# Two-layer transformer encoder with windowed and memory attention and squared-activation MLP

A Trainium2 kernel in Tile, and a series of changes to it. Each change is traced through the code, then its result is given.

The kernel runs two encoder layers on 256 tokens of width 2048, keeping the residual `h` in SBUF. Each fp32 operand is split into a high part by ScalarE and a low part by VectorE, and TensorE sums three products of the parts in PSUM. In the MLP, 64 up products read `hT`, and 60 steps form the down projection from seven-product blocks `p1` to `p7`; eight plain pieces finish blocks 2 and 3. The work is a plan of grains whose loads, lifts and splits are issued a fixed number of grains ahead, while `later` and `past` place side work among them. Tile draws the semaphores and passes the slots of each tag, such as the one slot of `wide` or the two of `uh`, `ul` and `U`, from tile to tile.

## The inputs

The reference program's inputs, by name, type and shape:

~~~text
x: float32 [1, 256, 2048]
mem: float32 [1, 256, 2048]
mem_norm: float32 [2048]
attn_norm: float32 [2, 2048]
mlp_norm: float32 [2, 2048]
a_w_in: float32 [1, 2048, 5120]
a_rpb: float32 [1, 12, 15, 31]
b_w_in: float32 [1, 2048, 3072]
b_q_norm: float32 [1, 128]
b_k_norm: float32 [1, 128]
w_mem_kv: float32 [2, 2048, 1024]
w_o: float32 [2, 2048, 2048]
w_up: float32 [2, 2048, 8192]
w_down: float32 [2, 8192, 2048]
final_norm: float32 [2048]
~~~

## The kernel

This version passes the check below. Parts that the changes do not touch are left out, as marked.

~~~python
import math
from contextlib import ExitStack, nullcontext
import numpy as np
import concourse.bass as bass
import concourse.tile as tile
from concourse import mybir
from concourse._compat import with_exitstack
F32 = mybir.dt.float32
F32R = mybir.dt.float32r
BF16 = mybir.dt.bfloat16
AF = mybir.ActivationFunctionType
ALU = mybir.AluOpType
AX = mybir.AxisListType
P = 128
D = 2048
SEQ = 256
NT = SEQ // P
KT = D // P
DFF = 8192
HD = 128
NH = 12
NKV = 4
NMH = 4
GRID_W = 64
WIN_H, WIN_W = 8, 16
ROWS = SEQ // GRID_W
THETA = 10000.0
EPS = 1e-6
SCALE = HD**-0.5
CH = 2048
HALF = CH // 2
FIRST_CHUNKS = 3
UPS = DFF // P
LEAD = 6
RUNS = ((1, 4), (0, 8), (1, 8), (0, 8), (1, 8), (0, 8), (1, 8), (0, 8))
STEPPED = [sum(n for x, n in RUNS if x == q) for q in range(2)]
REST = (0, 1, 2, 3)
LEFT = REST[2:]
LIFT_TWO = 54
GUARD = 3
MOVING_AT = 160
LAST_AT = 224
LAST_COPY_AT = 32
U_AT = 96
STILL_AT = 64
ENTRY_AT = 192
LONGER = {"hi": 128, "lo": 128}
COPY_AT = 384
MASKED = -1e30
C_COS = 0
C_SIN = C_COS + NT * HD
C_QN = C_SIN + NT * HD
C_KN = C_QN + HD
C_END = C_KN + HD
XW = KT * SEQ
GAINS = 5 * KT
G_MEM, G_A0, G_A1, G_M0, G_M1 = range(5)
NEAR = 160
STEP = SEQ - NEAR
class Work:
    def __init__(self, kind, src, acts, first, begins, last, start, done):
        self.kind, self.src, self.acts = kind, src, acts
        self.first, self.begins, self.last, self.start, self.done = first, begins, last, start, done
        self.early = self.behind = self.last_block = False
class Shifted:
    def __init__(self, room):
        self.room = room
    def __getitem__(self, key):
        _, k, s = key
        at = k * 512 + (s.start or 0)
        if k == KT - 1:
            at = k * 512 + (0 if s.start else SEQ + LAST_AT // 4)
        return self.room[:, at : at + SEQ]
class Plain:
    def __init__(self, shifted, last):
        self.shifted, self.last = shifted, last
    def __getitem__(self, key):
        _, k, s = key
        return self.shifted[key] if s.start or k < KT - 1 else self.last
class Near:
    def __init__(self, x):
        self.x = x
    def part(self, n):
        return self.x[:, n * SEQ : (n + 1) * SEQ]
    def out(self, ps):
        return ps
class Far:
    def __init__(self, x, head):
        self.x, self.head = x, head
    def part(self, n):
        return self.x[:, n, :, self.head, :]
    def out(self, ps):
        return ps.rearrange("p (c j) -> p c j", j=32)
class Entered:
    def __init__(self, room):
        self.rest = room[:, STILL_AT // 4 :][:, : HALF - P]
        self.first = room[:, (STILL_AT + ENTRY_AT) // 4 + HALF - P :][:, :P]
    def __getitem__(self, key):
        s = key[1]
        return self.rest[:, s.start - P : s.stop - P] if s.start else self.first
class Joined:
    def __init__(self, first, second):
        self.first, self.second = first, second
    def __getitem__(self, key):
        s = key[1]
        return self.second[:, s.start - HALF : s.stop - HALF] if s.start >= HALF else self.first[:, s]
class Grain:
    def __init__(self, run, after=None, load=None, pre=None, prep=None, ahead=(8, 5, 3), lift=None):
        self.run, self.after, self.stages = run, after, (load, lift, pre, prep)
        self.ahead = ahead[0], 8, *ahead[1:]
@with_exitstack
def encoder_kernel(ctx: ExitStack, tc: tile.TileContext, t: dict, out: bass.AP):
    nc = tc.nc
    pools = {}
    def opened(name, side="left", space=None, bufs=1):
        kw = {"space": space} if space else {}
        manager = tc.tile_pool(name=name, bufs=bufs, side=side, reuse_waits="tile", **kw)
        pools[name] = manager, manager.__enter__()
        return pools[name][1]
    def closed(*names):
        for name in names:
            pools.pop(name)[0].__exit__(None, None, None)
    const = opened("const")
    keep = opened("keep")
    small = opened("small", bufs=3)
    dram = opened("dram", space=bass.MemoryType.DRAM)
    class at:
        pass
    def open_sums(layer=1, banks=4):
# ... lines 130 to 132 left out
    def open_ring():
        at.ring = opened("ring")
        at.cat = opened("cat")
        for pool in (at.ring, at.cat):
            pool.tile([P, 64], F32, tag="pad", name="pad")
    def open_work():
        at.work = opened("work", side="right", bufs=2)
    open_sums(banks=2)
    open_ring()
    open_work()
    first = const.tile([P, GAINS + NT * D], F32, name="first")
    gains, mem0 = first[:, :GAINS], first[:, GAINS:]
    h = mem0.rearrange("p (a b) -> p a b", a=NT)
    raws = [at.ring.tile([P, CH], F32, tag="raw", bufs=3, name=f"raw{c}") for c in range(FIRST_CHUNKS)]
    def load_mem(j):
        s = slice(GAINS + j * 512 if j else 0, GAINS + (j + 1) * 512)
        nc.sync.dma_start(first[:, s], t["mem_rest"][j - 1] if j else t["mem_first"])
    for q in range(4):
        s = slice(q * 512, (q + 1) * 512)
        load_mem(2 * q)
        for c in range(FIRST_CHUNKS):
# ... lines 154 to 157 left out
    for c, src in ((FIRST_CHUNKS, t["w_km0"][3]), (FIRST_CHUNKS + 1, t["w_vm0"][0])):
        soon[c] = at.work.tile([P, CH], F32, tag="l4", name="raw_l4")
        for part in (slice(0, HALF), slice(HALF, CH)) if c == FIRST_CHUNKS else (slice(0, CH),):
            nc.sync.dma_start(soon[c][:, part], src[:, part])
    ident = const.tile([P, P], F32, name="ident")
    ones = const.tile([P, P], F32, name="ones")
    nc.gpsimd.memset(ones, 1.0)
    mhalf = const.tile([P, 8], F32, name="mhalf")
    nc.gpsimd.memset(mhalf, -0.5)
    warm = const.tile([P, 1], F32, name="warm")
    nc.scalar.activation(warm, mhalf[:, :1], AF.Exp)
    idle = at.att.tile([P, P], F32, tag="att", bufs=at.banks, name="idle")
    for _ in range(10):
        nc.tensor.matmul(idle, ones, ones, start=True, stop=True)
    def gain(which, k):
        return gains[:, which * KT + k : which * KT + k + 1]
# ... lines 174 to 178 left out
    def halves_of(w):
        tiles = {}
        def load():
            tiles["raw"] = loaded(w.src, "U")
# ... lines 183 to 188 left out
        def prep(hf):
            if hf == 0:
                n = plan.index(w)
                if n in soon:
                    tiles["raw"] = soon.pop(n)
                else:
                    tiles["raw"] = at.ring.tile([P, CH], F32, tag="raw", bufs=3, name="raw")
                    box["load"] = nc.sync.dma_start(tiles["raw"], w.src)
            src = tiles["raw"][:, hf * HALF : (hf + 1) * HALF]
            if w.behind and hf == 1:
                tiles[hf] = new_half(w.kind)
                past(lambda: box.update(behind=split(*tiles[hf], src)),
                     box["cat" if w.last_block else "pT", NH - 2])
            elif plan[plan.index(w) - 1].last_block:
                tiles[hf] = new_half(w.kind)
                past(lambda: split(*tiles[hf], src), (box["added"], box["added"]) if hf else box["cat", NH - 1])
            elif w.behind and w.last_block and box["layer"]:
                tiles[hf] = new_half(w.kind)
                last = box["scaled", 2 * 4 + 1]
                past(lambda: split(*tiles[hf], src), (last, last))
            elif w.kind == "S" and hf == 0 and plan[plan.index(w) - 1].kind == "M":
                tiles[hf] = entered_half(src)
            else:
                tiles[hf] = new_half(w.kind)
                box["weights"] = split(*tiles[hf], src)
        def run(hf):
            if hf == 0:
                w.start(w)
            hi, lo = tiles.pop(hf)
            if w.kind == "S":
                s_products(w, hf * (KT // 2), KT // 2, hi, lo)
            else:
                if w.behind and w.last_block:
                    late_products(w, hf, hi, lo)
                    return
                if w.behind and hf == 1:
                    for i in range(NT):
                        m_products(w, w.first + 2, 1, i, hi, lo, False, False)
                    def rest():
                        for i in range(NT):
                            box["late"] = m_products(w, w.first + 3, 1, i, hi[:, 512:], lo[:, 512:], False, True)
                        w.done(w)
                    box["rest_of"] = rest
                    return
                for i in range(NT):
                    box["late"] = m_products(w, w.first + 2 * hf, 2, i, hi, lo, w.begins and hf == 0,
                                             w.last and hf == 1)
        def after():
            if w.last and not (w.behind and not w.last_block):
                w.done(w)
            if w.early == "last":
                to_work()
# ... lines 241 to 263 left out
    def new_half(kind):
        s = slice(STILL_AT // 4, STILL_AT // 4 + HALF) if kind == "S" else slice(0, HALF)
        return tuple(at.ring.tile([P, HALF + n], F32R, tag=x, bufs=4, name=x)[:, s] for x, n in LONGER.items())
    def entered_half(src):
        hi = at.ring.tile([P, HALF + LONGER["hi"]], F32R, tag="hi", bufs=4, name="hi")[:, STILL_AT // 4 :][:, :HALF]
        lo = Entered(at.ring.tile([P, HALF + LONGER["lo"]], F32R, tag="lo", bufs=4, name="lo"))
# ... lines 270 to 274 left out
    def later(n, fn, *args):
        pending.append((state["tick"] + n, fn, args))
# ... lines 277 to 298 left out
    def s_products(w, k0, nk, hi, lo):
        products(w.ps, w.acts(), k0, nk, hi, lo)
# ... lines 301 to 315 left out
    def begin():
        box["memT"] = at.cat.tile([P, KT, 512], F32R, tag="cat", name="memT")
        tiles = {}
        for w in plan[:FIRST_CHUNKS]:
            w.start(w)
        for q in range(4):
            s = slice(q % 2 * 512, q % 2 * 512 + 512)
            def memory(k):
                return split_pair(box["memT"], mem0[:, k * SEQ : (k + 1) * SEQ], G_MEM, k)
            def weights(c):
                if q % 2 == 0:
                    tiles[c] = new_half("S")
                return split(*(x[:, s] for x in tiles[c]), raws[c][:, q * 512 : (q + 1) * 512])
            for fn, n in ((memory, 4 * q), (memory, 4 * q + 1), (weights, 0), (memory, 4 * q + 2), (memory, 4 * q + 3),
                          (weights, 1), (weights, 2)):
                for ins in fn(n):
                    if q == 0:
                        pin(ins)
            for c, w in enumerate(plan[:FIRST_CHUNKS]):
                s = slice(q % 2 * 512, q % 2 * 512 + 512)
                s_products(w, 4 * q, 4, *(x[:, s] for x in tiles[c]))
        for w in plan[:FIRST_CHUNKS]:
            w.done(w)
# ... lines 339 to 361 left out
    def add_s(src, acts, done, place=None):
        def start(w):
            if place != 1:
                box["ps_s"] = at.acc.tile([P, 512], F32, tag="acc", name="ps_s")
            w.ps = box["ps_s"][:, (place or 0) * SEQ :][:, :SEQ]
        plan.append(Work("S", src, acts, 0, True, True, start, done))
    def add_m(srcs, acts, done, banks=None):
        add_ms([(srcs, done)], acts, [(0, c) for c in range(len(srcs))], banks)
    def parts_of(name):
        return lambda k, i: tuple(box[name][:, k, b * SEQ + i * P : b * SEQ + (i + 1) * P] for b in range(2))
    def add_ms(blocks, acts, order, banks=None):
        ps = {}
        for n, (b, c) in enumerate(order):
            begins = all(o[0] != b for o in order[:n])
            def start(w, b=b, begins=begins):
                if begins:
                    both = two_banks("ps_m") if banks else None
                    ps[b] = [both[:, i] if banks else at.acc.tile([P, 512], F32, tag="acc", name="ps_m")
# ... lines 380 to 382 left out
            plan.append(Work("M", blocks[b][0][c], acts, c * 4, begins, last, start, blocks[b][1]))
    def split(dst_hi, dst_lo, src):
        first = nc.scalar.activation(dst_hi, src, AF.Copy)
        return first, nc.vector.tensor_tensor(dst_lo, src, dst_hi.bitcast(F32), op=ALU.subtract)
    def rstd_of(ss, n, name):
        w = ss.shape[-1]
        v = small.tile([P, w], F32, tag="rs_v", name=f"{name}_v")
        nc.vector.tensor_scalar(v, ss, 1.0 / n, EPS, op0=ALU.mult, op1=ALU.add)
        r = small.tile([P, w], F32, tag="rs_r", name=f"{name}_r")
        nc.gpsimd.tensor_tensor(r, v, mhalf[:, :w], op=ALU.pow)
        return r
    def transposed(dst, src, ks, which):
        for a in range(0, len(ks), 2):
            pt = at.att.tile([P, 2, SEQ], F32, tag="att", bufs=at.banks, name="pt_n")
# ... lines 397 to 410 left out
    def along_free(r, res):
        blocks = at.work.tile([P, 4, NT, 32], F32, tag="sc", bufs=3, name="r_t")
# ... lines 413 to 417 left out
    def summed(ps, name, row, factor=1.0):
        s = at.work.tile([P, SEQ], F32, tag="sum_s", name=f"{name}_s")
        nc.vector.scalar_tensor_tensor(s, ps, factor, row, op0=ALU.mult, op1=ALU.mult)
        return s
    def softmaxed(sc, src):
        n = sc.shape[-1]
        nm = small.tile([P, NT], F32, tag="nm", name="nm")
        sm = small.tile([P, NT], F32, tag="sm", name="sm")
# ... lines 426 to 429 left out
        rs = small.tile([P, NT], F32, tag="rs", name="rs")
# ... lines 431 to 433 left out
    def two_banks(name):
        return at.att.tile([P, NT, 512], F32, tag="two", bufs=1, name=name)
    def attend_near(qT, kT, bias):
# ... lines 437 to 445 left out
        room = at.work.tile([P, NT * SEQ], F32, tag="sc", bufs=3, name="sc")
# ... lines 447 to 452 left out
    def attend(qT, kT, bias=None):
# ... lines 454 to 456 left out
        sc_ps = at.att.tile([P, NT, SEQ], F32, tag="att", bufs=at.banks, name="sc_ps")
# ... lines 458 to 465 left out
        sc = at.work.tile([P, NT, SEQ], F32, tag="sc", bufs=3, name="sc")
        softmaxed(sc, sc_ps)
        return sc
    def attend2(sc):
        pt = at.att.tile([P, NT, SEQ], F32, tag="att", bufs=at.banks, name="pt_a")
# ... lines 471 to 474 left out
        pT = at.work.tile([P, 2, NT, SEQ], F32R, tag="pT", bufs=2 + box["layer"], name="pT")
        return pT, split(pT[:, 0], pT[:, 1], pt)
    def far_blocks(src, room):
        blocks = room[0].rearrange("p (b t k j) -> p b t k j", b=4, t=NT, k=4)
        raw = room[1].rearrange("p (t a k j) -> p t a k j", t=NT, a=4, k=4)
# ... lines 480 to 486 left out
    def arrived(dst, raw, k0, which):
        for n in range(4):
            split_pair(dst, raw[:, :, :, n], which, k0 + n, by_quarters=True)
    def turned_near(room):
        blocks = at.work.tile([P, NT * SEQ], F32, tag="sc", bufs=3, name="sc_t")
# ... lines 492 to 496 left out
        pT = at.work.tile([P, 2, NT * SEQ], F32R, tag="pT", bufs=2 + box["layer"], name="pT_t")
# ... lines 498 to 506 left out
    def turned(sc):
        if len(sc.shape) == 2:
            return turned_near(sc)
        blocks = at.work.tile([P, 4, NT, NT, 32], F32, tag="sc", bufs=3, name="sc_t")
# ... lines 511 to 513 left out
        pT = at.work.tile([P, 2, 4, NT, NT * 32], F32R, tag="pT", bufs=2 + box["layer"], name="pT_t")
# ... lines 515 to 522 left out
    def attend3(pT, v, head, cat):
        av = at.att.tile([P, 512], F32, tag="att", bufs=at.banks, name="av")
# ... lines 525 to 541 left out
        if near:
            src = at.work.tile([P, SEQ], F32, tag="sum_s", name="av_s")
# ... lines 544 to 574 left out
    ssq = [keep.tile([P, NT, 4], F32, name=f"ssq{i}") for i in range(4)]
    def get(name):
        return lambda: box[name]
    def wide(name, at=0):
        room = keep.tile([P, KT * 512 + P], F32R, tag="wide", name=name)
        return room[:, at // 4 : at // 4 + KT * 512].rearrange("p (a b) -> p a b", b=512)
    def shifted(name):
        return Shifted(keep.tile([P, KT * 512 + P], F32R, tag="wide", name=name))
    def keys(name):
        return at.work.tile([P, NMH, 512], F32R, tag="keys", bufs=1, name=name)
    def values(tag, name, bufs=None):
        return at.work.tile([P, 2, NT, 512], F32R, tag=tag, bufs=bufs, name=name)
    def head_of(v, hd):
        return lambda part, kt: v[:, part, kt, hd * HD : (hd + 1) * HD]
# ... lines 589 to 594 left out
    mem_k = dram.tile([P, NMH, 512], F32, name="mem_k")
    mem_v = dram.tile([P, NT, 2, 512], F32, name="mem_v")
    def km_done(layer, hd):
# ... lines 598 to 602 left out
        def put(w):
# ... lines 604 to 608 left out
            else:
                k = at.work.tile([P, 512], F32R, tag="b_y2", name="km_w")
# ... lines 611 to 613 left out
    def vm_done(layer):
        def f(w):
# ... lines 616 to 619 left out
            for i in range(NT):
                v = at.work.tile([P, 2, 512], F32R, tag="pT", name="vm_w")
# ... lines 622 to 627 left out
        def load():
            with tc.issue_after(box["load"].ins):
                nc.sync.dma_start(box["km"].bitcast(F32), mem_k)
                for i in range(NT):
                    nc.sync.dma_start(box["vm"][:, :, i, :].bitcast(F32), mem_v[:, i])
# ... lines 633 to 637 left out
    mem_sq = at.work.tile([P, 512], F32, tag="b_o", bufs=3, name="mem_sq")
    def mem_squares(j):
# ... lines 640 to 642 left out
        else:
            y = at.work.tile([P, 512], F32, tag="b_y", name="mem_y")
            pin(nc.scalar.activation(y, m, AF.Square))
            nc.vector.tensor_tensor(mem_sq, mem_sq, y, op=ALU.add)
    def mem_stats():
        pt = at.att.tile([P, 512], F32, tag="att", bufs=at.banks, name="pt_m")
# ... lines 649 to 651 left out
        box["mem_col"] = keep.tile([P, NT], F32, name="mem_col")
        nc.vector.tensor_copy(box["mem_col"], rstd_of(pt[:, :NT], D, "mem"))
        box["mem_row"] = at.work.tile([P, SEQ], F32, tag="mem_row", bufs=1, name="mem_row")
        along_free(box["mem_col"], box["mem_row"])
    def x_load():
# ... lines 657 to 659 left out
        for a in range(2):
            y = at.work.tile([P, 8, SEQ], F32, tag="l4", name="xT")
            pin(nc.sync.dma_start(y.rearrange("p a b -> p (a b)"), t["xT"][:, a * XW // 2 : (a + 1) * XW // 2]))
            box["xT"].append(y)
    def x_stats():
        ss = small.tile([P, NT], F32, tag="ss0", name="x_ss")
        for i in range(NT):
            for b in range(4):
                sq = at.work.tile([P, 512], F32, tag="b_y", name="sq")
                nc.scalar.activation(sq, h[:, i, b * 512 : (b + 1) * 512], AF.Square, accum_out=ssq[0][:, i, b : b + 1])
        nc.vector.tensor_reduce(ss, ssq[0], axis=AX.X, op=ALU.add)
        box["x_col"] = keep.tile([P, NT], F32, name="x_col")
        nc.vector.tensor_copy(box["x_col"], rstd_of(ss, D, "x"))
        box["x_row"] = at.work.tile([P, SEQ], F32, tag="x_row", bufs=1, name="x_row")
# ... lines 674 to 681 left out
    GH = 4
# ... lines 683 to 687 left out
    def a_q_done(hd):
        def f(w):
            q = at.work.tile([P, 512], F32R, tag="b_y", name="qT")
# ... lines 691 to 694 left out
    def a_k_done(hd):
        def f(w):
            k = at.work.tile([P, 512], F32R, tag="b_y2", name="kT")
            s = summed(w.ps, "k", box["x_row"])
            split(k[:, :SEQ], k[:, SEQ:], s)
            b = at.work.tile([P, (ROWS + 2) * GRID_W], F32, tag="b_o", bufs=3, name="bias")
# ... lines 701 to 703 left out
    def a_qm_done(hd):
        def f(w):
            if hd == 0:
                box["cat"] = at.cat.tile([P, KT, 512], F32R, tag="cat", name="cat0")
            q = at.work.tile([P, 512], F32R, tag="b_y", name="qmT")
# ... lines 709 to 719 left out
    def sum_squares(which, i, nb):
        sq = at.side.tile([P, 512], BF16, tag="junk", bufs=1, name="sq")
        nc.scalar.activation(sq, h[:, i, nb * 512 : (nb + 1) * 512], AF.Square,
                             accum_out=ssq[which][:, i, nb : nb + 1])
    def mean_square(which, n, name):
        s = small.tile([P, NT], F32, tag="ss0", name="ss_t")
        nc.vector.tensor_reduce(s, ssq[which][:, :, :n], axis=AX.X, op=ALU.add)
        v = keep.tile([P, NT], F32, tag=name, name=name)
# ... lines 728 to 733 left out
    def o_done(layer, nb):
        which = 2 * layer
        def guard():
            box["near"] = mean_square(which, GUARD, "near")
            box["scale"] = keep.tile([P, NT], F32, tag="scale", name="scale")
            nc.gpsimd.tensor_tensor(box["scale"], box["near"], mhalf[:, :NT], op=ALU.pow)
            box["hT"] = shifted(f"hT{layer}")
        def begun():
            y = at.side.tile([P, NT, 512], F32, tag="T", bufs=2, name="h_s")
# ... lines 743 to 745 left out
        def scaled(b):
            if b < 2:
                box["room", b] = at.side.tile([P, 2, 1024], F32, tag="b", bufs=3, name="h_t")
                y = box["room", b][:, 0]
            else:
                y = at.side.tile([P, 1024], F32, tag="T", bufs=2, name="h_s")
            for i in range(NT):
                nc.scalar.activation(y[:, i * 512 : (i + 1) * 512], h[:, i, b * 512 : (b + 1) * 512], AF.Copy,
                                     scale=box["scale"][:, i : i + 1])
            box["raw", b] = far_blocks(lambda i: y[:, i * 512 : (i + 1) * 512], (box["room", b % 2][:, 1], y))
        def landed(b):
            arrived(box["hT"], box["raw", b], b * 4, (G_M0, G_M1)[layer])
        def inv():
            v = mean_square(which, 4, "full")
            box["inv"] = keep.tile([P, NT], F32, tag="inv", name="inv")
            nc.vector.reciprocal(v, v)
            nc.vector.tensor_tensor(box["inv"], v, box["near"], op=ALU.mult)
            box["ninv"] = keep.tile([P, NT], F32, tag="ninv", name="ninv")
            nc.vector.tensor_scalar(box["ninv"], box["inv"], -1.0, None, op0=ALU.mult)
        def f(w):
            if nb == 0:
                closed("work")
                at.side = opened("side", side="right")
            def add():
                for i in range(NT):
                    hs = h[:, i, nb * 512 : (nb + 1) * 512]
                    added = nc.vector.tensor_tensor(hs, w.ps[i], hs, op=ALU.add)
                if nb == 0:
                    box["added"] = added
# ... lines 775 to 785 left out
            if nb == 3:
# ... lines 787 to 790 left out
                box["ready"] = transposed(box["hT"], lambda i, k: y[:, i, k % 4 * P : (k % 4 + 1) * P],
                                          list(range(12, KT)), (G_M0, G_M1)[layer])
                later(8, past, add)
                later(10, past, squares)
                later(12, past, inv)
        return f
    def add_o(layer):
        first, second, third, late = 3, 0, 1, 2
        for n in (0, 2):
            if n:
                order = [(b, c) for b in range(2) for c in range(4)]
            else:
                order = [(b, c) for b in range(2) for c in (first, second)]
                order += [(b, c) for c in (third, late) for b in range(2)]
            add_ms([([t[f"w_o{layer}"][nb * 4 + c] for c in range(4)], o_done(layer, nb)) for nb in (n, n + 1)],
                   parts_of("cat"), order)
            if layer and n == 0:
                plan[-1].behind = plan[-2].behind = plan[-1].last_block = True
    FIRST = ("p3", 6, 0), ("p1", 0, 1), ("p2", 2, 2)
    SECOND = ("p7", 4, 0), ("p6", 5, 1), ("p4", 1, 2), ("p5", 3, 3)
    def side_pair(place):
        s = slice(place // 4, place // 4 + HALF)
        return tuple(at.side.tile([P, HALF + 64], F32R, tag=n, bufs=2, name=n)[:, s] for n in ("uh", "ul"))
    def half_of_side(raw, hf, place=0):
        tiles = side_pair(place)
        box.setdefault("splits", []).append(split(*tiles, raw[:, hf * HALF : (hf + 1) * HALF]))
        return tiles
    def loaded(src, tag):
        raw = at.side.tile([P, CH], F32, tag=tag, bufs=3 if tag == "b" else 2, name=f"raw_{tag}")
        nc.sync.dma_start(raw, src)
        return raw
    def up_grains(layer, m):
        own = {}
        lead = m < LEAD
        def load():
            own["raw"] = loaded(t[f"w_up{layer}"][m], "U")
        def prep(hf):
            with tc.issue_after(box["summed"].ins) if m in (1, 2) else nullcontext():
                prepared(hf)
        def prepared(hf):
            half = 2 * m + hf
            if lead and (half in (2, 4) or half > 4 and half % 3 == 2):
                if half < 5:
                    room = at.side.tile([P, 2, HALF], F32R, tag="b", bufs=3, name="u_b")
                    own[hf] = room[:, 0], room[:, 1]
                else:
                    s = slice(U_AT // 4, U_AT // 4 + HALF)
                    own[hf] = tuple(at.mlp.tile([P, CH], F32R, tag=x, name=f"u_{x}")[:, s] for x in ("th", "tl"))
                box["splits"].append(split(*own[hf], own["raw"][:, hf * HALF : (hf + 1) * HALF]))
            else:
                own[hf] = half_of_side(own["raw"], hf)
            if not lead and hf == 0:
                room = at.side.tile([P, 256], F32R, tag="junk", bufs=1, name="u_0")
                own["first"] = room[:, COPY_AT // 4 :][:, :P]
                nc.scalar.activation(own["first"], own["raw"][:, :P], AF.Copy)
        def run(hf):
            if m == hf == 0:
                closed("cat", "ring")
                at.mlp = opened("mlp")
                box["z"] = [at.mlp.tile([P, 4, 512], F32, tag=f"z{q}", name=f"z{q}") for q in range(2)]
                box["z_set"] = set()
                last = at.mlp.tile([P, 14 * P], F32R, tag="a", bufs=6, name="hT_l")[:, LAST_COPY_AT // 4 :][:, :SEQ]
                nc.scalar.activation(last, box["hT"][:, KT - 1, :SEQ].bitcast(F32), AF.Copy)
                box["hT0"] = Plain(box["hT"], last)
            if hf == 0:
                if lead:
                    own["ps"] = at.acc.tile([P, 512], F32, tag="acc", name="ps_u")[:, :SEQ]
                else:
                    own["ps"] = sum_of("up")[:, :SEQ]
            with tc.issue_after(box["late"].ins) if m == hf == 0 else nullcontext():
                products(own["ps"], box["hT0" if lead else "hT"], hf * (KT // 2), KT // 2, *own.pop(hf),
                         keep_order=not lead, first=own.pop("first", None))
        def after():
            squared(layer, m, own["ps"])
# ... lines 865 to 867 left out
    def squared(layer, m, ps):
        e = m % 2
        if e == 0:
            box["c"] = at.mlp.tile([P, 8, P], F32, tag="c", bufs=2, name="c")
# ... lines 872 to 878 left out
        if pair >= max(STEPPED):
            a = at.mlp.tile([P, 2, 4, P], F32R, tag="a", bufs=6, name="a_p")
            split(a[:, 0], a[:, 1], c[:, :4])
        else:
            nc.vector.tensor_tensor(c[:, 4, :], c[:, 0, :], c[:, 2, :], op=ALU.subtract)
            nc.vector.tensor_tensor(c[:, 5:7, :], c[:, 0:8:4, :], c[:, None, 1, :].to_broadcast([P, 2, P]), op=ALU.add)
            box["made"] = nc.vector.tensor_tensor(c[:, 7, :], c[:, 3, :], c[:, 6, :], op=ALU.subtract)
            a = at.mlp.tile([P, 2, 7, P], F32R, tag="a", bufs=6, name="a_s")
            split(a[:, 0], a[:, 1], c[:, 1:])
            if pair >= min(STEPPED):
                n = pair - min(STEPPED)
                if n == 0:
                    box["a_0"] = at.mlp.tile([P, max(STEPPED) - min(STEPPED), 2, P], F32R, tag="a", bufs=6, name="a_0")
                split(box["a_0"][:, n, 0], box["a_0"][:, n, 1], c[:, 0])
        box["a", pair] = a
        if m == UPS - 1 and layer == 1:
            later(2, load_gf)
    def left_of(k, i):
        pair, block = min(STEPPED) + k // 2, k % 2 * 2 + i
        a = box["a", pair]
        if pair < max(STEPPED):
            if block == 0:
                return tuple(box["a_0"][:, pair - min(STEPPED), b, :] for b in range(2))
            block -= 1
        return tuple(a[:, b, block, :] for b in range(2))
    def down_grains(layer, n, begins, ends, sooner):
        q, j = STEPS[n]
        own = {}
        alone = n - (UPS - LEAD)
        def load():
            own["b"] = at.side.tile([P, 4, 512], F32, tag="b", bufs=3, name="b")
            nc.sync.dma_start(own["b"].rearrange("p a b -> p (a b)"),
                              t[f"w_pair{layer}"][j * 2 + q])
        def behind(fn, far=4):
            return (lambda: past(fn, box["splits"][-far])) if n < 2 else fn
        def lift():
            b, s = own["b"], at.side.tile([P, 4, 512], F32, tag="T", bufs=2, name="t")
# ... lines 916 to 929 left out
        def prep_first():
            src = own["b"].rearrange("p a b -> p (a b)")[:, : 3 * 512]
            if alone == 1:
                parts = [side_pair(0) for _ in range(2)]
                for tiles, s in zip(parts, (slice(0, HALF), slice(HALF, 3 * 512))):
                    split(*(x[:, : s.stop - s.start] for x in tiles), src[:, s])
                own["first"] = tuple(Joined(*x) for x in zip(*parts))
                return
            own["first"] = tuple(at.mlp.tile([P, 3 * 512], F32R, tag=x, name=x) for x in ("bh", "bl"))
            split(*own["first"], src)
        def prep_second():
            if alone == 0:
                own["second"] = tuple(at.side.tile([P, CH], F32R, tag="U", bufs=2, name=x) for x in ("eh", "el"))
            else:
                own["second"] = tuple(at.mlp.tile([P, CH], F32R, tag=x, name=x) for x in ("th", "tl"))
            with tc.issue_after(box["relu"].ins) if n == 0 else nullcontext():
                split(*own["second"], own["t"].rearrange("p a b -> p (a b)"))
        def run(which, products):
            if n == 0 and which == "first":
                open_strassen(layer)
            hi, lo = own.pop(which)
            a = box["a", j]
            for name, ai, bi in products:
                if begins:
                    sum_of(name)
                ps, s = box["ps"][name], slice(bi * 512, (bi + 1) * 512)
                ins = nc.tensor.matmul(ps, a[:, 0, ai, :], hi[:, s], start=begins, stop=False)
                pin(ins)
                nc.tensor.matmul(ps, a[:, 0, ai, :], lo[:, s], start=False, stop=False)
                nc.tensor.matmul(ps, a[:, 1, ai, :], hi[:, s], start=False, stop=ends)
        def after(products):
            if ends:
                for name, _, _ in products:
                    taken(q, name)
        def after_second():
# ... lines 965 to 967 left out
            if ends and j == STEPPED[q] - 1:
                folded(q, 0.5 if n == len(STEPS) - 1 else 3)
                if n == len(STEPS) - 1:
                    for nb in (0, 1):
                        later(3 + 2 * nb, down_done(layer, nb), None)
        return [Grain(lambda: run("first", FIRST), lambda: after(FIRST), load, behind(pre), behind(prep_first, 4 if n else 1),
                      (12, 8, 4) if sooner else (12, 5, 4), behind(lift)),
                Grain(lambda: run("second", SECOND), after_second, None, None, behind(prep_second), SOONER)]
    def open_strassen(layer):
        closed(*[x for x in reversed(list(pools)) if x in ("ps_acc", "ps_att")])
        at.sums = opened("ps_sums", space=bass.MemoryType.PSUM)
        first = ["p3", "up", "p1", "p2"]
        second = ["p5"] + [x[0] for x in SECOND[:3]]
        box["ps"], box["unused"] = {}, set()
        for x in first + second if layer else second + first:
            box["ps"][x] = at.sums.tile([P, 512], F32, tag=x, name="ps_u" if x == "up" else x)
            box["unused"].add(x)
    def sum_of(name):
        if name in box["unused"]:
            box["unused"].remove(name)
        else:
            box["ps"][name] = at.sums.tile([P, 512], F32, tag=name, name="ps_u" if name == "up" else name)
        return box["ps"][name]
    def columns_of(i, q, b):
        return h[:, i, q * 1024 + b * 512 : q * 1024 + (b + 1) * 512]
    def add_scaled(hs, src, factor):
        nc.vector.scalar_tensor_tensor(hs, src, factor, hs, op0=ALU.mult, op1=ALU.add)
# ... lines 995 to 1005 left out
    DIRECT = {"p2": (1, 0), "p3": (1, 1), "p4": (0, 0)}
    SHARED = ("p1", "p5", "p6", "p7")
    def folded(q, gap):
        z1, z5, z6, z7 = (box["z"][q][:, n, :] for n in range(4))
        inv, ninv = box["inv"], box["ninv"]
        def add(d, x, y, op=ALU.add):
            return lambda: nc.vector.tensor_tensor(d, x, y, op=op)
        def out(i, b, z, factor):
            return lambda: add_scaled(columns_of(i, q, b), z, factor[:, i : i + 1])
        for n, fn in enumerate((out(1, 0, z1, inv), add(z6, z6, z1, ALU.subtract), add(z7, z6, z7, ALU.subtract),
                                out(0, 0, z7, inv), add(z6, z6, z5, ALU.subtract), out(1, 1, z6, inv),
                                add(z7, z7, z5, ALU.subtract),
                                out(0, 1, z7, ninv))):
            later(1 + int(gap * n), lambda fn=fn: past(fn, box["splits"][-2]))
    def plain_grains(layer, nb, at_chunk):
        last = layer == 1 and nb == REST[-1]
        w = Work("M", None, left_of, 0, True, True, None, finish if last else down_done(layer, nb))
        nc_ = len(chunks_left(nb))
        own = {}
        def load(c):
            own[c] = loaded(t[f"w_plain{layer}"][at_chunk + c], "b")
        def prep(c, hf):
            room = "buut"[(at_chunk + c) % 2 * 2 + hf]
            if room == "u":
                own[c, hf] = half_of_side(own[c], hf, MOVING_AT)
            else:
                own[c, hf] = tuple(at.mlp.tile([P, HALF], F32R, tag=room + x, name=f"{x}_p") for x in "hl")
                box["rest"] = split(*own[c, hf], own[c][:, hf * HALF : (hf + 1) * HALF])
        PIECES = [(c, hf, (2 - nc_ + c) * 4 + hf * 2, 2) for c in range(nc_) for hf in range(2)]
        def begin():
            if nb == LEFT[0]:
                closed("ps_sums")
                open_sums(layer)
            w.ps = [at.acc.tile([P, 512], F32, tag="acc", name="ps_m") for _ in range(NT)]
            if last:
                w.ps.append(at.acc.tile([P, 512], F32, tag="acc", name="ps_m"))
        def run(n):
            if last:
                return
            c, hf, k0, nk = PIECES[n]
            if n == 0:
                begin()
            for i in range(NT):
                m_products(w, k0, nk, i, *own[c, hf], n == 0, n == len(PIECES) - 1)
        def after():
            if not last:
                w.done(w)
                return
            begin()
            for i, bank, part in ((0, 0, (0, 512)), (1, 1, (0, 256)), (1, 2, (256, 512))):
                for n, (c, hf, k0, nk) in enumerate(PIECES):
                    m_products(w, k0, nk, i, *own[c, hf], n == 0, n == len(PIECES) - 1, keep_order=True, part=part,
                               bank=bank)
                w.done(w, i, bank, *part)
        return [Grain(lambda n=n: run(n), after if n == len(PIECES) - 1 else None,
                      (lambda c=c: load(c)) if hf == 0 else None, None, lambda c=c, hf=hf: prep(c, hf), SOON)
                for n, (c, hf, _, _) in enumerate(PIECES)]
    SOON, SOONER = (8, 5, 4), (8, 8, 4)
    STEPS = steps_of_runs()
    def add_mlp(layer):
        for m in range(LEAD):
            plan.extend(up_grains(layer, m))
        for n, (q, _) in enumerate(STEPS):
            begins = n == 0 or STEPS[n - 1][0] != q
            ends = n == len(STEPS) - 1 or STEPS[n + 1][0] != q
            up = up_grains(layer, LEAD + n) if LEAD + n < UPS else []
            down = down_grains(layer, n, begins, ends, n >= len(STEPS) - 5)
            plan.extend((down[0], *up, down[1]))
        c = 0
        for nb in LEFT:
            plan.extend(plain_grains(layer, nb, c))
            c += len(chunks_left(nb))
    def load_gf():
        box["gf"] = keep.tile([P, D], F32, tag="wide", name="gf")
        nc.sync.dma_start(box["gf"], bass.AP(tensor=t["gf"].tensor, offset=t["gf"].offset, ap=[[0, P], [1, D]]))
    def times_gf(nb):
        s = slice(nb * 512, (nb + 1) * 512)
        for i in range(NT):
            nc.vector.tensor_tensor(h[:, i, s], h[:, i, s], box["gf"][:, s], op=ALU.mult)
    def down_done(layer, nb):
        def f(w):
            if w:
                for i in range(NT):
                    add_scaled(h[:, i, nb * 512 : (nb + 1) * 512], w.ps[i], box["inv"][:, i : i + 1])
            for i in range(NT):
                sum_squares(2 * layer + 1, i, nb)
            if layer == 1:
                later(1, times_gf, nb)
                return
            n = REST.index(nb)
            if n == 0:
                box["nT"] = wide("nT1", 480)
            def turn():
                if n == 1:
                    both = at.mlp.tile([P, 2, 1024], F32, tag=f"z{1 - RUNS[-1][0]}", name="n_z")
                    room = both[:, 0], both[:, 1]
                else:
                    room = [at.side.tile([P, 1024], F32, tag="T", bufs=2, name="n_t") for _ in range(2)]
                box["raw", nb] = far_blocks(lambda i: h[:, i, nb * 512 : (nb + 1) * 512], room)
            def come():
                arrived(box["nT"], box["raw", nb], nb * 4, G_A1)
            if n < 2:
                later(1, turn)
                later(3, come)
            elif n == 2:
                later(2, lambda: past(turn, box["rest"]))
                later(7, lambda: past(come, box["early", 1]))
            else:
                later(2, lambda: past(turn, box["early", 0]))
                later(5, lambda: past(come, box["weights"]))
                closed("mlp")
                open_ring()
                def norm():
                    box["rstd"] = keep.tile([P, NT], F32, name="rstd1")
                    v = mean_square(1, 4, "full")
                    nc.gpsimd.tensor_tensor(box["rstd"], v, mhalf[:, :NT], op=ALU.pow)
                later(2, norm)
        return f
    def finish(w, i, bank, begin, end):
        def mean(src, before):
            m = small.tile([P, 1], F32, tag="rs_v", name="fin_v")
            nc.vector.scalar_tensor_tensor(m, src, 1.0 / D, before, op0=ALU.mult, op1=ALU.add)
            return m
        x, y = D - 512 + begin, D - 512 + end
        hs = h[:, i, x:y]
        nc.vector.scalar_tensor_tensor(hs, w.ps[bank][:, begin:end], box["inv"][:, i : i + 1], hs,
                                       op0=ALU.mult, op1=ALU.add)
        if begin:
            m = small.tile([P, 1], F32, tag="rs_v", name="fin_v")
            sq = at.side.tile([P, 3, 512], F32, tag="T", bufs=2, name="sq_t")[:, 0, : end - begin]
            nc.vector.tensor_tensor_reduce(sq, hs, hs, 1.0 / D, box["mean"], ALU.mult, ALU.add, m)
        else:
            q = small.tile([P, 1], F32, tag="ss0", name="ss_f")
            sq = at.side.tile([P, 512], BF16, tag="junk", bufs=1, name="sq")
            nc.scalar.activation(sq[:, begin:end], hs, AF.Square, accum_out=q)
        if begin == 0:
            s = small.tile([P, 1], F32, tag="rs_r", name="ss_t")
            nc.vector.tensor_reduce(s, ssq[3][:, i, :3], axis=AX.X, op=ALU.add)
            v = small.tile([P, 1], F32, tag="rs_v", name="fin_v")
# ... lines 1145 to 1150 left out
        r = small.tile([P, 1], F32, tag="rs_r", name="fin_r")
# ... lines 1152 to 1160 left out
    def rope_tables(name, c, factor=1.0):
        cst = box["cst"]
        g = cst[:, c : c + HD]
        cg = at.work.tile([P, NT, HD], F32, tag="cos", bufs=1, name=f"cos_{name}")
        sg = at.work.tile([P, NT, HD], F32, tag="sin", bufs=1, name=f"sin_{name}")
# ... lines 1166 to 1175 left out
    def rope_load():
        box["cst"] = at.work.tile([P, C_END], F32, tag="l4", name="cst")
        pin(nc.sync.dma_start(box["cst"], t["cst"]))
        later(4, rope_tables, "k", C_KN)
    def heads_T(src, nh, dst):
        for a in range(0, nh, 2):
            pt = at.att.tile([P, 2, SEQ], F32, tag="att", bufs=at.banks, name="pt_h")
# ... lines 1183 to 1187 left out
    def room_of_head(name):
        return at.work.tile([P, 1024], F32, tag="pT", bufs=3, name=name)
    def keys_far(src, dst):
        far_blocks(lambda i: src[i], (room_of_head("h_b"), dst[:, 1].bitcast(F32).rearrange("p c k j -> p (c k j)")))
# ... lines 1192 to 1194 left out
    def queries_far(src):
        box["q_raw"] = far_blocks(lambda i: src[i], (room_of_head("h_b"), room_of_head("h_r")))
# ... lines 1197 to 1199 left out
    def queries_aside(src):
        raws = []
        for i in range(NT):
            blocks, raw = (at.work.tile([P, 512], F32, tag=x, name=f"{x}_h") for x in ("b_y2", "b_y"))
# ... lines 1204 to 1215 left out
    def normed_heads(w, wait=False):
# ... lines 1217 to 1228 left out
        for i in range(NT):
            y2 = at.work.tile([P, 4, HD], F32, tag="b_y2", name="b_y2")
            ss = small.tile([P, 4], F32, tag="b_ss", name="b_ss")
# ... lines 1232 to 1236 left out
            y = at.work.tile([P, 4, HD], F32, tag="b_y", name="b_y")
            for j in range(4):
                nc.scalar.activation(y[:, j, :], w.ps[i][:, j * HD : (j + 1) * HD], AF.Copy, scale=r[:, j : j + 1])
            o = at.work.tile([P, 4, HD], F32, tag="b_o", bufs=2, name="b_o")
# ... lines 1241 to 1247 left out
    def b_k_done(w):
        outs = normed_heads(w)
        box["kT"] = at.work.tile([P, 2, NT * 4, NKV, 32], F32R, tag="keys", bufs=1, name="kT1")
# ... lines 1251 to 1256 left out
    def b_q_done(blk):
        def f(w):
            outs = normed_heads(w, blk == 2)
            qT = at.work.tile([P, 4, 512], F32R, tag="l4", name="qT1")
# ... lines 1261 to 1277 left out
    def b_qm_done(w):
        outs = []
        rs = small.tile([P, NT], F32, tag="mx", name="qm_s")
        nc.vector.tensor_scalar(rs, box["rstd"], SCALE, None, op0=ALU.mult)
        for i in range(NT):
            y = at.work.tile([P, 4, HD], F32, tag="b_y", name="b_ym").rearrange("p a b -> p (a b)")
            nc.scalar.activation(y, w.ps[i], AF.Copy, scale=rs[:, i : i + 1])
            outs.append(y)
        qT = at.work.tile([P, 4, 512], F32R, tag="l4", name="qmT1")
        box["cat"] = at.cat.tile([P, KT, 512], F32R, tag="cat", name="cat1")
# ... lines 1288 to 1291 left out
    def blocks(nb):
        return [t["w_b"][nb * 4 + c] for c in range(4)]
# ... lines 1294 to 1327 left out
def chunks_left(nb):
    return range((STEPPED[nb // 2] - min(STEPPED)) // 2, (DFF // P // 2 - min(STEPPED)) // 2)
def s_chunks(w):
    n = w.shape[1] // P
    return np.ascontiguousarray(w.reshape(KT, P, n, P).transpose(2, 1, 0, 3)).reshape(n, P, CH)
# ... lines 1333 to 1344 left out
def by_feature(x):
    return np.ascontiguousarray(x.T.reshape(KT, P, SEQ).transpose(1, 0, 2)).reshape(P, XW)
def by_blocks(x):
    return np.ascontiguousarray(x.reshape(P, -1, 512).transpose(1, 0, 2))
def columns(v):
    return np.ascontiguousarray(v.reshape(KT, P).T)
# ... lines 1351 to 1364 left out
def by_column():
    return np.arange(SEQ).reshape(ROWS, GRID_W).T.reshape(-1)
# ... lines 1367 to 1375 left out
def kernel(**inputs):
# ... lines 1377 to 1383 left out
    def by_tile(x):
        return x.reshape(NT, P, HD).transpose(1, 0, 2).reshape(P, NT * HD)
# ... lines 1386 to 1415 left out
    t = {
        n: nc.dram_tensor(f"in_{n}", v.shape, mybir.dt.from_np(v.dtype), kind="ExternalInput").ap()
        for n, v in arrays.items()
    }
    out = nc.dram_tensor("out_0", (SEQ, D), F32, kind="ExternalOutput").ap()
# ... lines 1421 to 1425 left out
~~~

## The check

Each version is built for the chip and then run in the instruction-level simulator with its race detector on. The run must end, and the outputs must be finite and agree with the reference within bounds. A version can fail by a data race (a PSUM bank conflict among them), a semaphore race, a deadlock, NaN or inf, wrong values, a read of memory that it has not written, or a refusal by the build. The simulator fills memory that was never written with NaN and refuses most reads of bytes that still belong to an earlier tile. Tile gives a tile its slot at its first write; tiles of one tag take their slots in the order in which the code first writes them, while other ready work may be reordered; a deadlock over slots is found when the kernel is built.

## Change 1, to the kernel above

~~~diff
--- before.py
+++ after.py
@@ -1025,11 +1025,10 @@
         def load(c):
             own[c] = loaded(t[f"w_plain{layer}"][at_chunk + c], "b")
         def prep(c, hf):
-            room = "buut"[(at_chunk + c) % 2 * 2 + hf]
-            if room == "u":
+            if (at_chunk + c) % 2 == 0:
                 own[c, hf] = half_of_side(own[c], hf, MOVING_AT)
             else:
-                own[c, hf] = tuple(at.mlp.tile([P, HALF], F32R, tag=room + x, name=f"{x}_p") for x in "hl")
+                own[c, hf] = tuple(at.mlp.tile([P, HALF], F32R, tag="bt"[hf] + x, name=f"{x}_p") for x in "hl")
                 box["rest"] = split(*own[c, hf], own[c][:, hf * HALF : (hf + 1) * HALF])
         PIECES = [(c, hf, (2 - nc_ + c) * 4 + hf * 2, 2) for c in range(nc_) for hf in range(2)]
         def begin():
~~~

The change puts both halves of even plain chunks in `uh`/`ul` and the halves of odd chunks in `bh`/`bl` and `th`/`tl`. Two things are to be checked: whether the two `uh`/`ul` slots pass from the last step's `Joined` operands to the even halves without a circular wait, and whether the instructions held behind `box["splits"]` and `box["rest"]` still have an order that can complete.

With step 59's first grain called i, the eight plain pieces stand at i+2 to i+9, each split four grains ahead. The `uh`/`ul` order becomes the two `Joined` pairs, chunk 0's halves, then chunk 2's. Chunk 0 takes the slots freed by the nine `FIRST` matmuls of grain i, which read no plain half; chunk 2 takes chunk 0's after grains i+2 and i+3. `bh`/`bl` pass from step 58, and `th`/`tl` from step 59, to chunks 1 and 3. Layer 1's block 3 multiplies only in `after` and holds two `u`, one `b` and one `t` half: exactly the slots there are. No wait turns back.

`folded` fires one to four ticks after grain i+1, behind `box["splits"][-2]`, a split of chunk 0 or 2. Chunk 2's split waits on chunk 0's products, and those use no `box["z"]`, which `folded` works on.

`down_done(0, 2)` uses `box["rest"]` two ticks after i+5. Chunk 3's second half, due at i+5, has set it; its split waits on grain i+5's products, not on `turn`. Both chains end.

Verdict: it passes the check.

Result: the version passed the check.

## Change 2, on top of change 1

~~~diff
--- before.py
+++ after.py
@@ -1023,7 +1023,7 @@
         nc_ = len(chunks_left(nb))
         own = {}
         def load(c):
-            own[c] = loaded(t[f"w_plain{layer}"][at_chunk + c], "b")
+            own[c] = loaded(t[f"w_plain{layer}"][at_chunk + c], "Ub"[(at_chunk + c) % 2])
         def prep(c, hf):
             if (at_chunk + c) % 2 == 0:
                 own[c, hf] = half_of_side(own[c], hf, MOVING_AT)
~~~

The change loads even plain chunks into tag `U` and leaves odd ones in tag `b`. Two things are to be checked: whether the first writes of the `U` tiles, with `eh` and `el` among them, come in an order in which each slot can be released, and whether the even chunk's splits into `uh`/`ul` can run without waiting on products that need `eh` and `el`.

Call step 58's second grain p; step 59's grains are p+1 and p+2, and chunk 0's first half is p+3. `SOON` loads chunk 0 eight grains ahead, at p-5. `SOONER` splits into `eh` and `el` four ahead, at p-4. In tag `U`, with `bufs=2`, chunk 0's raw tile is thus written before `eh`. These two fill both slots once the raws of m = 62 and 63 have left, and `el` must wait. `eh` leaves only after grain p's products, which also read `el`, so `el` needs chunk 0's slot.

Chunk 0's raw tile leaves after both its halves are split into `uh`/`ul`. Step 59's two `side_pair` tiles, due at p-3, come before chunk 0's first half, due at p-1, and hold both slots of `uh`.

Those pairs leave after grain p+1's `FIRST` matmuls, which `run` issues and fixes with `pin(ins)` after grain p's. Grain p waits on `el`. The circle is `el`, chunk 0's raw tile, the `uh` pairs, grain p+1, grain p, `el`: a deadlock in layer 0's build.

Verdict: it deadlocks.

Result: the version deadlocked.

~~~text
DeadlockException: Deadlock detected!
Tile el_11134 (needed by I-11136, InstTensorTensor from kernel.py::386) is waiting for a slot of tag 'U' of pool 'side' (bufs=2); all of that tag's slots are held by eh_11133, raw_U_11102.
Tile uh_11208 (needed by I-11210, InstActivation from kernel.py::385) is waiting for a slot of tag 'uh' (without tag= or offset=, a tile's tag is its name) of pool 'side' (bufs=2); all of that tag's slots are held by uh_11173, uh_11175.
Tile h_p_11344 (needed by I-11346, InstActivation from kernel.py::385) is waiting for a slot of tag 'bh' of pool 'mlp' (bufs=1); all of that tag's slots are held by h_p_11242.
Tile h_p_11264 (needed by I-11266, InstActivation from kernel.py::385) is waiting for a slot of tag 'th' of pool 'mlp' (bufs=1); all of that tag's slots are held by th_11193.
[cut]
~~~

## Change 3, to the kernel above

~~~diff
--- before.py
+++ after.py
@@ -971,7 +971,7 @@
                     for nb in (0, 1):
                         later(3 + 2 * nb, down_done(layer, nb), None)
         return [Grain(lambda: run("first", FIRST), lambda: after(FIRST), load, behind(pre), behind(prep_first, 4 if n else 1),
-                      (12, 8, 4) if sooner else (12, 5, 4), behind(lift)),
+                      (12, 8, 3 if alone == 1 else 4) if sooner else (12, 5, 4), behind(lift)),
                 Grain(lambda: run("second", SECOND), after_second, None, None, behind(prep_second), SOONER)]
     def open_strassen(layer):
         closed(*[x for x in reversed(list(pools)) if x in ("ps_acc", "ps_att")])
~~~

The change shortens the preparation lead of the last step's first grain from 4 to 3. Two things are to be checked: whether its two `side_pair` tiles still come between the last up halves and the first plain half in the `uh`/`ul` order, and whether its splits, now issued nearer the `th`/`tl` split of the same step, wait on nothing that waits on them.

`Grain` stores the leads as load 12, lift 8, pre 8 and prep 3, so only the splits of this grain move. Call the grain i: its splits are now due at i-3. The last up half, m = 63, hf = 1, runs at i-4, and its own split precedes that run. The first plain half in `uh`/`ul` under `"buut"` is chunk 0's second, grain i+3, due four ahead at i-1. The `uh`/`ul` order is unchanged: up halves, two `side_pair` tiles, plain halves.

The second grain of step 59 is i+1 with a lead of 4, so its `th`/`tl` split is due at i-3 too. The `side_pair` tiles wait for the two slots held by m = 63's halves, freed by up products at i-5 and i-4. `th`/`tl` wait for step 57's second products at i-3, since step 58 used `eh` and `el`. The two `side_pair` splits read `own["b"]` and the `th`/`tl` split reads `own["t"]`, loaded and lifted earlier.

Neither stage reads the other's tiles, and the products that free their slots belong to grains before step 59. In either issue order on ScalarE and VectorE both complete without waiting on grain i.

Verdict: it passes the check.

Result: the version passed the check.
